# A change to a kernel

A Trainium2 kernel in raw Bass. Each change is traced through the code before it is run; then its result is given, and at the end why.

## The inputs

From the reference program:

~~~python
D_MODEL = 1024
BATCH = 1
SEQ = 1024
DEPTH = 1
DEC_BATCH = 1
DEC_SEQ = 32
PAST_LEN = 2048
CHUNK = 64
D_MIX = D_MODEL
D_MLSTM = D_MIX // 2
N_MLSTM_HEADS = 4
DH = D_MLSTM // N_MLSTM_HEADS
D_POOL = D_MIX - D_MLSTM
POOL_WINDOWS = (2, 4, 8, 16)
N_POOL_GROUPS = len(POOL_WINDOWS)
D_POOL_GROUP = D_POOL // N_POOL_GROUPS
POOL_STATE = max(POOL_WINDOWS) - 1
D_IN = 4 * D_MLSTM + 2 * N_MLSTM_HEADS + D_POOL
N_EXPERT_GROUPS = 4
EXPERTS_PER_GROUP = 4
N_EXPERTS = N_EXPERT_GROUPS * EXPERTS_PER_GROUP
TOP_K_INNER = 2
D_EXPERT = 512
EPS = 1e-6
M_INIT = -1e30
kernel_name = "hymba_mlstm_multipool_hiermoe_stream_step"
_drawn_inputs = setup_inputs
def setup_inputs(seed: int = 0) -> dict:
    key = jax.random.key(seed)
    ks = jax.random.split(key, 24)
    f32 = jnp.float32
    H = N_MLSTM_HEADS
    def nrm(k, shape, scale):
        return jax.random.normal(k, shape, f32) * scale
    b_gates = jnp.concatenate([nrm(ks[8], (DEPTH, H), 0.1),
                               jnp.linspace(3.0, 6.0, H, dtype=f32)[None, :] + nrm(ks[9], (DEPTH, H), 0.1)], axis=-1)
    return {
        'x_prompt': nrm(ks[0], (BATCH, SEQ, D_MODEL), 1.0),
        'x_sample': nrm(ks[1], (DEC_BATCH, DEC_SEQ, D_MODEL), 1.0),
        'state_mlstm_C': nrm(ks[2], (DEPTH, DEC_BATCH, H, DH, DH), 0.05),
        'state_mlstm_n': nrm(ks[3], (DEPTH, DEC_BATCH, H, DH), 0.05),
        'state_mlstm_m': nrm(ks[4], (DEPTH, DEC_BATCH, H), 1.0),
        'cache_pool': nrm(ks[5], (DEPTH, DEC_BATCH, POOL_STATE, D_POOL), 1.0),
        'norm1_g': 1.0 + nrm(ks[6], (DEPTH, D_MODEL), 0.02),
        'w_in': nrm(ks[7], (DEPTH, D_MODEL, D_IN), D_MODEL ** -0.5),
        'b_gates': b_gates,
        'mh_norm_g': 1.0 + nrm(ks[10], (DEPTH, D_MLSTM), 0.02),
        'pool_w': nrm(ks[11], (DEPTH, N_POOL_GROUPS, D_POOL_GROUP, D_POOL_GROUP), D_POOL_GROUP ** -0.5),
        'pool_scale': 1.0 + nrm(ks[12], (DEPTH, D_POOL), 0.1),
        'w_out': nrm(ks[13], (DEPTH, D_MIX, D_MODEL), D_MIX ** -0.5),
        'norm2_g': 1.0 + nrm(ks[14], (DEPTH, D_MODEL), 0.02),
        'w_router_group': nrm(ks[15], (DEPTH, D_MODEL, N_EXPERT_GROUPS), D_MODEL ** -0.5),
        'b_router_group': nrm(ks[16], (DEPTH, N_EXPERT_GROUPS), 0.01),
        'w_router_expert': nrm(ks[17], (DEPTH, D_MODEL, N_EXPERTS), D_MODEL ** -0.5),
        'b_router_expert': nrm(ks[18], (DEPTH, N_EXPERTS), 0.01),
        'w_gate': nrm(ks[19], (DEPTH, N_EXPERTS, D_MODEL, D_EXPERT), D_MODEL ** -0.5),
        'w_up': nrm(ks[20], (DEPTH, N_EXPERTS, D_MODEL, D_EXPERT), D_MODEL ** -0.5),
        'w_down': nrm(ks[21], (DEPTH, N_EXPERTS, D_EXPERT, D_MODEL), D_EXPERT ** -0.5),
        'norm_f_g': 1.0 + nrm(ks[22], (D_MODEL,), 0.02),
    }
def setup_inputs(seed=0):
    import zlib
    import numpy as np
    out = dict(_drawn_inputs(seed))
    spreads = {}
    factors = {'mh_norm_g': 3.517,
     'b_router_group': 5.02,
     'b_router_expert': 25.015,
     'norm_f_g': 8.017,
     'norm2_g': 3.296}
    for name, (base, spread) in spreads.items():
        noise = np.random.default_rng([zlib.crc32(name.encode()), seed]).standard_normal(out[name].shape)
        drawn = base * np.exp(spread * noise) if base else spread * noise
        out[name] = jnp.asarray(drawn.astype(out[name].dtype))
    for name, factor in factors.items():
        out[name] = (out[name] * factor).astype(out[name].dtype)
    return out
~~~

## The kernel

This version passes the check below. Parts that the changes do not touch are left out, as marked.

~~~python
import concourse.bass as bass
from concourse import mybir
from contextlib import ExitStack
def hymba_step(nc, x_prompt, x_sample, state_C, state_n, state_m, cache_pool, norm1_g, w_in, b_gates,
               mh_norm_g, pool_w, pool_scale, w_out, norm2_g, w_rg, b_rg, w_re, b_re,
               w_gate, w_up, w_down, norm_f_g,
               y_prompt, y_sample, C_prompt, n_prompt, m_prompt, pool_prompt,
               C_sample, n_sample, m_sample, pool_sample):
    F32, I32, U32 = mybir.dt.float32, mybir.dt.int32, mybir.dt.uint32
    ALU, ACT, AX = mybir.AluOpType, mybir.ActivationFunctionType, mybir.AxisListType
    P = 128
    D = x_prompt.shape[2]
    SEQ, DEC = x_prompt.shape[1], x_sample.shape[1]
    H, DH = state_C.shape[2], state_C.shape[3]
    DM = H * DH
    NG, GW = pool_w.shape[1], pool_w.shape[2]
    HIST = cache_pool.shape[2]
    DIN = w_in.shape[2]
    NE, FE = w_gate.shape[1], w_gate.shape[3]
    EG = w_rg.shape[2]
    EPG = NE // EG
    EPS = 1e-6
    M_INIT = -1e30
    KD = D // P
    KF = FE // P
    NT = SEQ // P + 1
    LAST = NT - 1
    DECP = 1
    TILE = [0, NT - 1] + list(range(1, NT - 1))
    ROWS = [DEC if t == DECP else P for t in range(NT)]
    START = [TILE[t] * P for t in range(NT)]
    PAIR = P + DEC
    TOK = SEQ + DEC
    V1 = DH + 1
    Q0, K0, V0, O0, G0, U0 = 0, DM, 2 * DM, 3 * DM, 4 * DM, 4 * DM + 2 * H
    NP, RP, NQ = 5, 30, 4
    BLOCK = NP * RP
    PIECE = D // NQ
    MAXB = -(-TOK // BLOCK)
    CAP = MAXB * BLOCK
    NB = NE + (2 * TOK - NE) // BLOCK
    TABLE = -(-(NE * CAP + 32 * NP) // P) * P
    NR = EG + NE
    YB = ((5, 0, 3), (6, 3, 6), (7, 6, 8))
    GB = (2, 3, 4, 0)
    KH, FH = KD // 2, KF // 2
    ids_d = nc.dram_tensor("ids_d", [TABLE, 1], I32).ap()
    h2_d = nc.dram_tensor("h2_d", [TOK, D], F32).ap()
    x1_d = nc.dram_tensor("x1_d", [TOK, D], F32).ap()
    YROWS = -(-NB * BLOCK // P) * P
    ye_d = nc.dram_tensor("ye_d", [YROWS, D], F32).ap()
    ctx = ExitStack()
    with ctx:
        def sb(name, shape, dt=F32):
            return ctx.enter_context(nc.sbuf_tensor(name, shape, dt))
        def sem(name):
            return ctx.enter_context(nc.semaphore(name))
        win = sb("win", [P, KD * DIN])
        win_v = win[:, :].rearrange("p (k n) -> p k n", k=KD)
# ... lines 60 to 71 left out
        sig = sb("sig", [P, 2, DM])
# ... lines 73 to 102 left out
        bgt = sb("bgt", [P, 2 * H])
# ... lines 104 to 109 left out
        sm = sb("sm", [P, 96])
# ... lines 111 to 120 left out
        HM = sb("HM", [P, P])
# ... lines 122 to 148 left out
        RING = 4
# ... lines 150 to 156 left out
        B = [ctx.enter_context(nc.psum_tensor(f"bank{i}", [P, 512], F32)) for i in range(8)]
        def bank(i, rows, a, b):
            return B[i][0:rows, 0:a * b].rearrange("p (a b) -> p a b", a=a)
        x_in = [sem(f"x_in{i}") for i in range(4)]
        names = ["win_v", "win_o", "win_q", "win_k", "win_gu", "wout_in", "g1_in", "ident_ready", "yslot_ready", "small_in", "ids_zeroed", "ye_zeroed",
                 "consts", "pool_step", "act_step", "dve_step",
                 "rs0", "xn_ready", "xT_done", "hT_ready", "v_done", "v_ready", "o_done", "eo_ready",
                 "sig_ready", "q_done", "q_ready", "k_done", "k_ready", "g_done", "gz_ready",
                 "gexp", "gu1", "gln", "gl_ready", "gT_done", "gT_read", "scan_ready", "hexp",
                 "hmT_done", "hmt_ready", "dec4_ready", "dec_done", "dcy_ready", "abc_done", "d_ready", "st_done",
                 "p_ready", "pt_ready", "kt_done", "kw_ready", "num_done", "upd_done", "nsb_ready",
                 "state_ready", "hv_ready", "hs0", "hm_ready", "hmt2_done", "mixa_ready", "u_done",
                 "u_ready", "dlt_ready", "pm_done", "mixb_ready", "out0_done", "out_done", "x1_ready", "rs20",
                 "xn2_ready", "x1_stored", "h2_stored", "h2T_done", "h2T_ready", "lo_done",
                 "lo_read", "rexp_in", "rexp", "route_ready", "rank_done", "rank_read", "slot_ready",
                 "scat0", "scat1", "hist_done", "hist_ready", "ul_ready", "ulT_done", "ul_out",
                 "stores", "table_ready"]
        S = {n: sem(n) for n in names}
# ... lines 175 to 183 left out
        mixed, fs0, yo_ready, back = sem("mixed"), sem("fs0"), sem("yo_ready"), sem("back")
        def hT_of(t, k):
            return hT[:, k, P:PAIR] if t == DECP else hT[:, k, 0:P]
        def m_before(t):
            return m0p[:, :] if t == 0 else m0s[:, :] if t == DECP else mfin[:, (TILE[t] - 1) % 2:(TILE[t] - 1) % 2 + 1]
        def m_after(t):
            c = 2 if t == DECP else TILE[t] % 2
            return mfin[:, c:c + 1]
        PAIRED = ((4, 0), (6, 1), (2, 5))
        def pair_of(which, t, n):
            b3, b1 = PAIRED[which]
            c0, c1 = (P, PAIR) if t == DECP else (0, P)
            return (B[b3][:, 0:3 * PAIR].rearrange("p (a b) -> p a b", a=3)[:, :, c0:c1] if n == 0
                    else B[b1][:, 0:PAIR].rearrange("p (a b) -> p a b", a=1)[:, :, c0:c1])
        def turn_a(t):
            return 2 + t % 2
        def turn_b(t):
            return 3 - t % 2
        def after(eng, name, count):
            eng.wait_ge(S[name], count)
        block = ctx.enter_context(nc.Block())
        SMALL = 14
        @block.sync
        def _(sp):
            def load_x(t):
                src = x_prompt[0, START[t]:START[t] + P, :] if t != DECP else x_sample[0, :, :]
                sp.dma_start(xbuf[0:ROWS[t], t % 4, :], src).then_inc(x_in[t % 4], 16)
            load_x(0)
            load_x(1)
            w_src = w_in[0, :, :].rearrange("(k p) n -> p k n", p=P)
            for c, name in ((V0, "win_v"), (O0, "win_o"), (Q0, "win_q"), (K0, "win_k")):
                sp.dma_start(win_v[:, :, c:c + DM], w_src[:, :, c:c + DM]).then_inc(S[name], 16)
            sp.dma_start(win_v[:, :, G0:DIN], w_src[:, :, G0:DIN]).then_inc(S["win_gu"], 16)
            after(sp, "small_in", 16 * SMALL)
            sp.dma_start(wout[:, :, :], w_out[0].rearrange("(k p) n -> p k n", p=P)).then_inc(S["wout_in"], 16)
            after(sp, "consts", 1)
            sp.dma_start(ids_d.rearrange("(p n) a -> p (n a)", p=P), zeros[:, :]).then_inc(S["ids_zeroed"], 16)
            load_x(2)
            load_x(3)
            def load_gate_up(e, half):
                for n, (dst, src) in enumerate(((wg, w_gate), (wu, w_up))):
                    sp.dma_start(dst[:, half * KH:(half + 1) * KH, :],
                                 src[0, bass.ds(e, 1), :, :].rearrange(
                                     "a (p k) f -> p (a k) f", p=P)[:, half * KH:(half + 1) * KH, :]
                                 ).then_inc(w_loaded[2 * half + n], 16)
            def load_down(e, half):
                sp.dma_start(wd[:, half * FH:(half + 1) * FH, :],
                             w_down[0, bass.ds(e, 1), :, :].rearrange(
                                 "a (k p) d -> p (a k) d", p=P)[:, half * FH:(half + 1) * FH, :]
                             ).then_inc(w_loaded[4 + half], 16)
            FILL = 4
            for t in range(NT):
                R = ROWS[t]
# ... lines 237 to 274 left out
            with sp.Fori(2, nblocks + 1) as j:
                e = sp.value_load(tabi[0:1, bass.ds(j - 1, 1)], min_val=0, max_val=NE - 1)
                for half in range(2):
                    sp.wait_ge(*((gu_half, j) if half == 0 else (gu_done, 4 * j)))
                    load_gate_up(e, half)
                for half in range(2):
                    sp.wait_ge(*((d0_used, j) if half == 0 else (dn_done, 3 * j)))
                    load_down(e, half)
            def store_y(t):
                R = ROWS[t]
                sp.wait_ge(yo_ready, t + 1)
                dst = y_prompt[0, START[t]:START[t] + R, :] if t != DECP else y_sample[0, :, :]
                sp.dma_start(dst, yo[t % 2][0:R, :]).then_inc(y_out[t % 2], 16)
# ... lines 288 to 293 left out
        def _(pool):
            step = [0]
            def link(ins):
                step[0] += 1
                ins.then_inc(S["pool_step"], 1)
                pool.wait_ge(S["pool_step"], step[0])
# ... lines 300 to 321 left out
            def carry_wait():
                g.tensor_tensor(pad[:, 1:2], pad[:, 0:1], pad[:, 0:1], ALU.mult).then_inc(carried, 1)
            def pool_mean(t):
                R = ROWS[t]
# ... lines 326 to 331 left out
                if t in (DECP, LAST):
                    g.tensor_copy(ulast[:, 1 if t == DECP else 0], cur[:, :, R:R + HIST]).then_inc(S["ul_ready"], 1)
                else:
                    link(g.tensor_copy(ulast[:, 0], cur[:, :, R:R + HIST]))
# ... lines 336 to 349 left out
            def causal(t):
                R = ROWS[t]
                after(pool, "p_ready", t + 1)
                g.affine_select(out=dexp[0:R, :, 0:R], in_=dexp[0:R, :, 0:R], compare_op=ALU.is_ge, fill=0.0,
                                base=0, pattern=[[0, H], [1, R]], channel_multiplier=-1).then_inc(S["pt_ready"], 1)
            def scatter(t):
                R = ROWS[t]
                after(pool, "slot_ready", t + 1)
                for n, name in enumerate(("scat0", "scat1")):
                    g.indirect_dma_start(out=ids_d, out_offset=bass.IndirectOffsetOnAxis(
                        ap=slots[0:R, n, t:t + 1].bitcast(U32), axis=0),
                        in_=tokid[0:R, TILE[t]:TILE[t] + 1], in_offset=None).then_inc(S[name], 16)
                    after(pool, name, 16 * (t + 1))
# ... lines 363 to 372 left out
            def gather_tokens():
                for c in range(NP):
                    g.indirect_dma_start(out=xg[:, c, :], out_offset=None, in_=h2_q,
                                         in_offset=bass.IndirectOffsetOnAxis(ap=idt[:, c:c + 1].bitcast(U32), axis=0)
                                         ).then_inc(gathered, 16)
            def load_ids(row):
                src = ids_d[bass.ds(row, 32 * NP), :].rearrange("(i a) o -> i (a o)", a=NP)
                pool.dma_start(idraw, src.unsqueeze(0).broadcast_to([NQ, 32, NP])).then_inc(ids_in, 16)
            def add_quarter():
                g.tensor_tensor(idt, idraw, qcol[:, :].broadcast_to([P, NP]), ALU.add).then_inc(carried, 1)
# ... lines 383 to 405 left out
            for t in range(NT):
                R = ROWS[t]
# ... lines 408 to 415 left out
        def _(act):
            step = [0]
            def link(ins):
                step[0] += 1
                ins.then_inc(S["act_step"], 1)
                act.wait_ge(S["act_step"], step[0])
            a = nc.scalar
            def rsqrt_start(src, rows, c, n, scale, done):
                link(a.activation(sm[0:rows, c:c + n], src, ACT.Ln, bias=epst[0:rows, :], scale=scale))
                a.activation(sm[0:rows, c + n:c + 2 * n], sm[0:rows, c:c + n], ACT.Exp, scale=-0.5).then_inc(S[done], 1)
            def norm_in(t):
                R = ROWS[t]
                act.wait_ge(x_in[t % 4], 16 * (t // 4 + 1))
                after(act, "xn_ready", t)
                after(act, "xT_done", t)
                link(a.activation(xn[0:R, :], xbuf[0:R, t % 4, :], ACT.Square, accum_out=sm[0:R, 0:1]))
                rsqrt_start(sm[0:R, 0:1], R, 1, 1, 1.0 / D, "rs0")
            def v_o(t):
                R, b = ROWS[t], t % 2
                after(act, "v_done", t + 1)
                a.activation(vaug[0:R, b, :, 0:DH], bank(turn_a(t), R, H, DH), ACT.Copy).then_inc(S["v_ready"], 1)
                after(act, "o_done", t + 1)
                if t >= 2:
                    after(act, "hm_ready", t - 1)
                a.activation(sig[0:R, b, :], B[turn_b(t)][0:R, :], ACT.Exp, scale=-1.0).then_inc(S["eo_ready"], 1)
            def decay_matrix(t):
                R = ROWS[t]
                after(act, "abc_done", t + 1)
                after(act, "hmt_ready", t + 1)
                after(act, "num_done", t)
                for h in range(H):
                    last = a.activation(dexp[0:R, h, 0:R], bank(4, R, H, R)[:, h], ACT.Exp, bias=hmt[0:R, h:h + 1])
                last.then_inc(S["d_ready"], 1)
            def route_exps(t):
                R = ROWS[t]
                after(act, "rexp_in", t + 1)
                a.activation(rt[0:R, 24:28], rt[0:R, 20:24], ACT.Exp, accum_out=rt[0:R, 28:29])
                a.activation(rt[0:R, 30:31], rt[0:R, 29:30], ACT.Exp).then_inc(S["rexp"], 1)
            def q_k_pair():
                for which, (dst, name, scale) in enumerate(((qT, "q", 1.0), (kT, "k", DH ** -0.5))):
                    after(act, name + "_done", 2)
                    for t in (0, DECP):
                        R, b = ROWS[t], t % 2
                        a.activation(dst[:, b, 0:3, 0:R], pair_of(which, t, 0), ACT.Copy, scale=scale)
                        a.activation(dst[:, b, 3:4, 0:R], pair_of(which, t, 1), ACT.Copy, scale=scale
                                     ).then_inc(S[name + "_ready"], 1)
            def u_pair():
                after(act, "u_done", 2)
                for t in (0, DECP):
                    R, b = ROWS[t], t % 2
                    a.activation(ubuf[:, b, 0:3, HIST:HIST + R], pair_of(2, t, 0), ACT.Copy)
                    a.activation(ubuf[:, b, 3:4, HIST:HIST + R], pair_of(2, t, 1), ACT.Copy).then_inc(S["u_ready"], 1)
            def q_k(t):
                R, b = ROWS[t], t % 2
                after(act, "q_done", t + 1)
                a.activation(qT[:, b, :, 0:R], bank(turn_a(t), P, H, R), ACT.Copy).then_inc(S["q_ready"], 1)
                after(act, "k_done", t + 1)
                a.activation(kT[:, b, :, 0:R], bank(turn_b(t), P, H, R), ACT.Copy, scale=DH ** -0.5).then_inc(S["k_ready"], 1)
            def gates_u(t):
                R, b = ROWS[t], t % 2
                after(act, "gz_ready", t + 1)
                a.activation(sm[0:R, 60:64], sm[0:R, 56:60], ACT.Exp, scale=-1.0).then_inc(S["gexp"], 1)
                after(act, "gu1", t + 1)
                a.activation(sm[0:R, 68:72], sm[0:R, 64:68], ACT.Ln).then_inc(S["gln"], 1)
                if t == 0:
                    u_pair()
                if t <= DECP:
                    return
                after(act, "u_done", t + 1)
                after(act, "dlt_ready", t)
                a.activation(ubuf[:, b, :, HIST:HIST + R], bank(turn_a(t), P, NG, R), ACT.Copy).then_inc(S["u_ready"], 1)
            def head_norm(t):
                R = ROWS[t]
                after(act, "hv_ready", t + 1)
                for h in range(H):
                    link(a.activation(nsb[0:R, h, 0:DH], isb[0:R, h, 0:DH], ACT.Square, accum_out=sm[0:R, 16 + h:17 + h]))
                rsqrt_start(sm[0:R, 16:20], R, 20, H, 1.0 / DH, "hs0")
            def head_exps(t):
                R = ROWS[t]
                mprev = m_before(t)
                after(act, "scan_ready", t + 1)
                a.activation(HM[32:32 + H, 0:R], A4[:, 0:R], ACT.Exp, bias=mprev)
                a.activation(HM[64:64 + H, 0:R], mrun[:, t % 2, 0:R], ACT.Exp, scale=-1.0)
                a.activation(HM[96:96 + H, 0:R], HM[0:H, 0:R], ACT.Exp, bias=A4[:, R - 1:R])
                a.activation(dec1[:, :], A4[:, R - 1:R], ACT.Exp, bias=mprev).then_inc(S["hexp"], 1)
            def mix_a(t):
                R = ROWS[t]
                after(act, "hmt2_done", t + 1)
                a.activation(mixT[:, 0:H, 0:R], bank(4, P, H, R), ACT.Copy).then_inc(S["mixa_ready"], 1)
            def norm_2(t):
                R = ROWS[t]
                after(act, "x1_ready", 2 * t + 2)
                after(act, "xn2_ready", t)
                after(act, "h2_stored", 16 * t)
                after(act, "h2T_done", t)
                link(a.activation(xn2[0:R, :], xbuf[0:R, t % 4, :], ACT.Square, accum_out=sm[0:R, 8:9]))
                rsqrt_start(sm[0:R, 8:9], R, 9, 1, 1.0 / D, "rs20")
            def small(dst, src):
                act.dma_start(dst, src, allow_slow_non_contiguous=True).then_inc(S["small_in"], 16)
# ... lines 515 to 560 left out
            with act.Fori(1, nblocks + 1) as j:
                for f in range(KF):
                    act.wait_ge(gu_done, 4 * j + (f + 1))
                    act.wait_ge(hid_ready, 4 * j + max(f - 1, 0))
                    a.activation(sgl[:, f % 2, :], B[GB[f]][:, 0:BLOCK], ACT.Silu).then_inc(silu_ready, 1)
                act.wait_ge(y_ready, 3 * j + 3)
# ... lines 567 to 570 left out
            for t in range(NT):
                R = ROWS[t]
# ... lines 573 to 577 left out
                link(a.activation(sm[0:R, c + 1:c + 2], sm[0:R, c:c + 1], ACT.Ln, bias=epst[0:R, :], scale=1.0 / D))
                a.activation(sm[0:R, c + 2:c + 3], sm[0:R, c + 1:c + 2], ACT.Exp, scale=-0.5).then_inc(fs0, 1)
        @block.vector
        def _(dve):
            step = [0]
            def link(ins):
                step[0] += 1
                ins.then_inc(S["dve_step"], 1)
                dve.wait_ge(S["dve_step"], step[0])
            v = nc.vector
            def wide(x, shape):
                return x.unsqueeze(2).broadcast_to(shape)
            def newton(rows, ss, y0, c, n, scale):
                t1, t2 = sm[0:rows, c:c + n], sm[0:rows, c + n:c + 2 * n]
                link(v.tensor_scalar(t1, ss, scale, EPS, ALU.mult, ALU.add))
                link(v.tensor_tensor(t2, y0, y0, ALU.mult))
                link(v.tensor_tensor(t2, t2, t1, ALU.mult))
                link(v.tensor_scalar(t2, t2, -0.5, 1.5, ALU.mult, ALU.add))
                link(v.tensor_tensor(t1, t2, y0, ALU.mult))
                return t1
            def norm_x(t):
                R = ROWS[t]
                after(dve, "rs0", t + 1)
                r = newton(R, sm[0:R, 0:1], sm[0:R, 2:3], 3, 1, 1.0 / D)
                after(dve, "xT_done", t)
                v.tensor_scalar(xn[0:R, :], xbuf[0:R, t % 4, :], r, None, ALU.mult).then_inc(S["xn_ready"], 1)
            def h_evac(t):
                R = ROWS[t]
                after(dve, "xT_done", t + 1)
                if t != DECP:
                    after(dve, "u_done", t)
                c = P if t == DECP else 0
                for n in range(2):
                    last = v.tensor_tensor(hT[:, 4 * n:4 * n + 4, c:c + R], bank(n, P, 4, R),
                                           wide(g1[:, 4 * n:4 * n + 4], [P, 4, R]), ALU.mult)
                last.then_inc(S["hT_ready"], 1)
            def h2_evac(t):
                R = ROWS[t]
                after(dve, "h2T_done", t + 1)
                after(dve, "lo_done", t)
                for n in range(2):
                    last = v.tensor_tensor(h2T[:, 4 * n:4 * n + 4, 0:R], bank(n, P, 4, R),
                                           wide(g2[:, 4 * n:4 * n + 4], [P, 4, R]), ALU.mult)
                last.then_inc(S["h2T_ready"], 1)
            def sigmoid_o(t):
                R, b = ROWS[t], t % 2
                after(dve, "eo_ready", t + 1)
                link(v.tensor_scalar(sig[0:R, b, :], sig[0:R, b, :], 1.0, None, ALU.add))
                link(v.reciprocal(sig[0:R, b, :], sig[0:R, b, :]))
                link(v.tensor_tensor(sig[0:R, b, :], sig[0:R, b, :], mhg[0:R, :], ALU.mult))
            def mix_start(t):
                R = ROWS[t]
                after(dve, "hmT_done", t + 1)
                after(dve, "d_ready", t)
                v.tensor_copy(hmt[0:R, :], B[7][0:R, 0:P]).then_inc(S["hmt_ready"], 1)
                after(dve, "dec_done", t + 1)
                v.tensor_copy(dcy[:, :], B[0][:, 0:H]).then_inc(S["dcy_ready"], 1)
                after(dve, "kt_done", t + 1)
                dve.wait_ge(S["hmt_ready"], t + 1)
                v.tensor_tensor(kw[0:R, :, :], bank(6, R, H, DH), wide(hmt[0:R, 96:96 + H], [R, H, DH]),
                                ALU.mult).then_inc(S["kw_ready"], 1)
# ... lines 639 to 641 left out
            def logits(t):
                R = ROWS[t]
                after(dve, "lo_done", t + 1)
                v.tensor_tensor(rt[0:R, 0:NR], B[7][0:R, 0:NR], brt[0:R, :], ALU.add).then_inc(S["lo_read"], 1)
                dve.wait_ge(S["lo_read"], t + 1)
            def first_max(R, src, mx, onehot, tmp):
                link(v.tensor_reduce(out=mx, in_=src, axis=AX.X, op=ALU.max))
                link(v.tensor_tensor(tmp, src, mx.broadcast_to([R, 4]), ALU.is_equal))
                link(v.scalar_tensor_tensor(out=tmp, in0=tmp, scalar=-8.0, in1=iof[0:R, 0:4], op0=ALU.mult, op1=ALU.add))
                link(v.tensor_reduce(out=rt[0:R, 159:160], in_=tmp, axis=AX.X, op=ALU.min))
                link(v.tensor_tensor(onehot, tmp, rt[0:R, 159:160].broadcast_to([R, 4]), ALU.is_equal))
            def routing(t):
                R = ROWS[t]
# ... lines 655 to 679 left out
            def places(t):
                R = ROWS[t]
                after(dve, "rank_done", t + 1)
                place = rt[0:R, 80:96]
                link(v.tensor_tensor(place, B[7][0:R, 0:NE], cnt[0:R, :], ALU.add))
                link(v.tensor_tensor(place, place, ecap[0:R, :], ALU.add))
                v.tensor_tensor(cnt[:, :], B[7][:, NE:2 * NE], cnt[:, :], ALU.add).then_inc(S["rank_read"], 1)
                for n in range(2):
                    link(v.tensor_tensor(rt[0:R, 96 + 16 * n:112 + 16 * n], oh[0:R, t, n, :], place, ALU.mult))
                    link(v.tensor_reduce(out=slotf[0:R, n, t:t + 1], in_=rt[0:R, 96 + 16 * n:112 + 16 * n], axis=AX.X, op=ALU.add))
                v.tensor_copy(slots[0:R, :, t:t + 1], slotf[0:R, :, t:t + 1]).then_inc(S["slot_ready"], 1)
            def numerators(t):
                R = ROWS[t]
# ... lines 693 to 699 left out
                v.tensor_tensor(nsb[0:R, 3:4, :], h3[:, 1:2], isb[0:R, 3:4, :], ALU.add).then_inc(S["nsb_ready"], 1)
                st = Cs if t == DECP else Cp
                for h in range(H):
                    src = B[6][:, 2 * V1:3 * V1] if h == 3 else bank(1, P, 3, V1)[:, h]
                    last = v.scalar_tensor_tensor(out=st[:, h, :], in0=st[:, h, :], scalar=dcy[:, h:h + 1], in1=src,
                                                  op0=ALU.mult, op1=ALU.add)
                last.then_inc(S["state_ready"], 1)
            def gate_logs(t):
                R = ROWS[t]
                gz, az, e, u, lnu = (sm[0:R, c:c + n] for c, n in ((48, 8), (56, 4), (60, 4), (64, 4), (68, 4)))
                nd, ru = sm[0:R, 72:76], sm[0:R, 76:80]
                z = gz[:, H:2 * H]
                after(dve, "g_done", t + 1)
                link(v.tensor_tensor(gz, B[7][0:R, 0:2 * H], bgt[0:R, :], ALU.add))
                v.scalar_tensor_tensor(out=az, in0=z, scalar=-1.0, in1=z, op0=ALU.mult, op1=ALU.max).then_inc(S["gz_ready"], 1)
                after(dve, "gT_done", t)
                link(v.tensor_copy(glg[0:R, 0:H], gz[:, 0:H]))
                after(dve, "gexp", t + 1)
                v.tensor_scalar(u, e, 1.0, None, ALU.add).then_inc(S["gu1"], 1)
                dve.wait_ge(S["gu1"], t + 1)
                link(v.scalar_tensor_tensor(out=nd, in0=u, scalar=1.0, in1=e, op0=ALU.subtract, op1=ALU.subtract))
                link(v.reciprocal(ru, u))
                link(v.tensor_tensor(nd, nd, ru, ALU.mult))
                after(dve, "gln", t + 1)
                link(v.tensor_tensor(nd, lnu, nd, ALU.subtract))
                v.scalar_tensor_tensor(out=glg[0:R, H:2 * H], in0=z, scalar=0.0, in1=nd, op0=ALU.min,
                                       op1=ALU.subtract).then_inc(S["gl_ready"], 1)
            def head_out(t):
                R, b = ROWS[t], t % 2
                den = sm[0:R, 88:92]
                dve.wait_ge(S["nsb_ready"], t + 1)
                raw = nsb[0:R, :, DH:V1]
                link(v.scalar_tensor_tensor(out=den.unsqueeze(2), in0=raw, scalar=-1.0, in1=raw, op0=ALU.mult, op1=ALU.max))
                link(v.tensor_tensor(den, den, hmt[0:R, 64:64 + H], ALU.max))
                link(v.reciprocal(den, den))
                v.tensor_tensor(isb[0:R, :, 0:DH], nsb[0:R, :, 0:DH], wide(den, [R, H, DH]), ALU.mult).then_inc(S["hv_ready"], 1)
                after(dve, "hs0", t + 1)
                r = newton(R, sm[0:R, 16:20], sm[0:R, 24:28], 28, H, 1.0 / DH)
                link(v.tensor_tensor(isb[0:R, :, 0:DH], isb[0:R, :, 0:DH], wide(r, [R, H, DH]), ALU.mult))
                v.tensor_tensor(isb[0:R, :, 0:DH], isb[0:R, :, 0:DH], sig[0:R, b, :].rearrange("p (h d) -> p h d", h=H),
                                ALU.mult).then_inc(S["hm_ready"], 1)
            def scans(t):
# ... lines 742 to 758 left out
            def mix_b(t):
                R = ROWS[t]
                after(dve, "pm_done", t + 1)
                after(dve, "out_done", t)
                v.tensor_tensor(mixT[:, H:H + NG, 0:R], bank(0, P, NG, R), wide(psc[:, :], [P, NG, R]),
                                ALU.mult).then_inc(S["mixb_ready"], 1)
            def residual(t):
                R = ROWS[t]
                for n, (name, b) in enumerate((("out0_done", turn_a(t)), ("out_done", turn_b(t)))):
                    after(dve, name, t + 1)
                    v.tensor_tensor(xbuf[0:R, t % 4, 512 * n:512 * n + 512], B[b][0:R, :],
                                    xbuf[0:R, t % 4, 512 * n:512 * n + 512], ALU.add).then_inc(S["x1_ready"], 1)
                after(dve, "rs20", t + 1)
                r = newton(R, sm[0:R, 8:9], sm[0:R, 10:11], 11, 1, 1.0 / D)
                after(dve, "h2_stored", 16 * t)
                after(dve, "h2T_done", t)
                v.tensor_scalar(xn2[0:R, :], xbuf[0:R, t % 4, :], r, None, ALU.mult).then_inc(S["xn2_ready"], 1)
# ... lines 776 to 785 left out
            for n in range(NG):
                link(v.tensor_scalar(inv0[:, n, :], iof[:, 1:17], float(2 << n), None, ALU.min))
            link(v.reciprocal(inv0[:, :, :], inv0[:, :, :]))
            after(dve, "small_in", 16 * SMALL)
            for i in range(NT + 2):
                if i + 1 < NT:
                    norm_x(i + 1)
                if i + 1 == DECP:
                    h_evac(DECP)
                if 2 <= i:
                    h2_evac(i - 2)
                if 2 <= i:
                    logits(i - 2)
                if 1 <= i <= NT:
                    mix_start(i - 1)
                if 2 <= i:
                    routing(i - 2)
                    places(i - 2)
# ... lines 804 to 825 left out
            NJ = NB + 1
            dve.wait_ge(S["rank_read"], NT)
            nb, ci, bs = (tabs[:, c * NE:(c + 1) * NE] for c in range(3))
            big = tabs[:, 3 * NE:3 * NE + NE * MAXB].rearrange("p (e k) -> p e k", e=NE)
# ... lines 830 to 853 left out
            def gather_turn(j):
                dve.wait_ge(gathered, 16 * NP * j)
                v.transpose(xgT.rearrange("p k a i -> p a k i"), xg.rearrange("p a (i k) -> p a k i", k=KD)).then_inc(xt_raw, 1)
                dve.wait_ge(xt_raw, j)
                flat = xgT.rearrange("p k a i -> p k (a i)")
                v.tensor_tensor(flat, flat, wide(g2m[:, :], [P, KD, NP * 32]), ALU.mult).then_inc(gx_ready, 1)
            def y_window(b, n):
                at = B[b][:, 0:n * BLOCK]
                return bass.AP(at.tensor, at.offset, [list(at.ap[0]), [BLOCK, n], [RP, NP], [1, 32]])
# ... lines 863 to 883 left out
            def combine(t):
                R = ROWS[t]
                for n, src in enumerate((ya, yb)):
                    dve.wait_ge(yrows[n][t % RING], 16 * (t // RING + 1))
                    for q in range(NQ):
                        xq = xa[t][0:R, :].rearrange("p (m q i) -> p m q i", m=KD, q=NQ)[:, :, q, :]
                        yq = src[t % RING][0:R, q * PIECE:(q + 1) * PIECE].rearrange("p (m i) -> p m i", m=KD)
                        last = v.scalar_tensor_tensor(out=xq, in0=yq, scalar=gates[0:R, n, t:t + 1], in1=xq,
                                                      op0=ALU.mult, op1=ALU.add)
                    last.then_inc(mixed, 1)
                    dve.wait_ge(mixed, 2 * t + n + 1)
            def norm_out(t):
                R, b, c = ROWS[t], t % 2, 8 * (t % 2)
                dve.wait_ge(fs0, t + 1)
                r = newton(R, sm[0:R, c:c + 1], sm[0:R, c + 2:c + 3], c + 3, 1, 1.0 / D)
                if t >= 2:
                    dve.wait_ge(y_out[b], 16 * (t // 2))
                v.scalar_tensor_tensor(out=yo[b][0:R, :], in0=xa[t][0:R, :], scalar=r, in1=nfg[0:R, :],
                                       op0=ALU.mult, op1=ALU.mult).then_inc(yo_ready, 1)
# ... lines 903 to 909 left out
        def _(pe):
            def mm(out, lhsT, rhs, first=True, last=True):
                return nc.tensor.matmul(out, lhsT, rhs, start=first, stop=last)
            def transposed(b, src, rows, name, n=4, sems=S):
                for k in range(n):
                    ins = nc.tensor.transpose(bank(b, P, n, rows)[:, k], src[:, k * P:(k + 1) * P], ident[0:rows, 0:rows])
                if name:
                    ins.then_inc(S[name], 1)
            def x_transposes(t):
                R = ROWS[t]
                after(pe, "xn_ready", t + 1)
                if t >= 1:
                    after(pe, "dcy_ready", t - 1)
                    after(pe, "mixb_ready", t - 1)
                transposed(0, xn[0:R, 0:512], R, None)
                after(pe, "state_ready", max(t - 1, 0))
                transposed(1, xn[0:R, 512:1024], R, "xT_done")
            def h2_transposes(t):
                R = ROWS[t]
                after(pe, "xn2_ready", t + 1)
                after(pe, "hT_ready", min(t + 3, NT))
                after(pe, "mixb_ready", t + 1)
                after(pe, "state_ready", t + 1)
                transposed(0, xn2[0:R, 0:512], R, None)
                transposed(1, xn2[0:R, 512:1024], R, "h2T_done")
            def rows_by(b, t, c, w, name):
                R = ROWS[t]
                for k in range(KD):
                    last = mm(B[b][0:R, 0:w], hT_of(t, k), win_v[:, k, c:c + w], k == 0, k == KD - 1)
                last.then_inc(S[name], 1)
            def cols_by(b, t, c, name):
                R = ROWS[t]
                for n in range(4):
                    for k in range(KD):
                        last = mm(bank(b, P, 4, R)[:, n], win_v[:, k, c + n * P:c + (n + 1) * P], hT[:, k, 0:R],
                                  k == 0, k == KD - 1)
                last.then_inc(S[name], 1)
            def cols_by_pair(which, c, name):
                for n in range(4):
                    out = B[PAIRED[which][0]][:, n * PAIR:(n + 1) * PAIR] if n < 3 else B[PAIRED[which][1]][:, 0:PAIR]
                    for k in range(KD):
                        last = mm(out, win_v[:, k, c + n * P:c + (n + 1) * P], hT[:, k, :], k == 0, k == KD - 1)
                last.then_inc(S[name], 2)
            def mix_start(t):
                R, b = ROWS[t], t % 2
                if t == 0:
                    after(pe, "q_ready", 2)
                    after(pe, "k_ready", 2)
                    after(pe, "u_ready", 2)
                after(pe, "hexp", t + 1)
                after(pe, "lo_read", max(t, 0))
                nc.tensor.transpose(B[7][0:R, 0:P], HM[:, 0:R], ident[:, :]).then_inc(S["hmT_done"], 1)
                after(pe, "mixa_ready", t)
                for h in range(H):
                    last = mm(bank(4, R, H, R)[:, h], sel[:, h, 0:R], A4[:, 0:R])
                last.then_inc(S["abc_done"], 1)
                after(pe, "dec4_ready", t + 1)
                after(pe, "h2T_ready", t)
                after(pe, "hT_ready", min(t + 2, NT))
                after(pe, "mixb_ready", t)
                mm(B[0][:, 0:H], ones[0:H, :], dec4[:, :]).then_inc(S["dec_done"], 1)
                after(pe, "hist_ready", 1)
                after(pe, "k_ready", t + 1)
                after(pe, "nsb_ready", t)
                for h in range(H):
                    last = mm(bank(5, R, H, R)[:, h], kT[:, b, h, 0:R], qT[:, b, h, 0:R])
                last.then_inc(S["st_done"], 1)
                after(pe, "state_ready", t)
# ... lines 978 to 980 left out
            def mix_sums(t):
# ... lines 982 to 986 left out
                for h in range(H):
                    mm(h3[0:R, 0] if h == 3 else bank(4, R, 3, V1)[:, h], qT[:, b, h, 0:R], st[:, h, :])
                after(pe, "pt_ready", t + 1)
                for h in range(H):
                    last = mm(h3[0:R, 1] if h == 3 else bank(5, R, 3, V1)[:, h], dexp[0:R, h, 0:R], vaug[0:R, b, h, :])
                last.then_inc(S["num_done"], 1)
                after(pe, "h2T_ready", t)
                for h in range(H):
                    last = mm(h3[:, 2] if h == 3 else bank(1, P, 3, V1)[:, h], kw[0:R, h, :], vaug[0:R, b, h, :])
                last.then_inc(S["upd_done"], 1)
            def gates_u(t):
                after(pe, "rank_read", max(t - 1, 0))
                after(pe, "hmt_ready", t)
                rows_by(7, t, G0, 2 * H, "g_done")
                if t == 0:
                    cols_by_pair(2, U0, "u_done")
                if t <= DECP:
                    return
                after(pe, "q_ready", t + 1)
                cols_by(turn_a(t), t, U0, "u_done")
            def gate_transposes(t):
                R = ROWS[t]
                after(pe, "gl_ready", t + 1)
                for n in range(2):
                    last = nc.tensor.transpose(B[7][0:H, n * P:n * P + R], glg[0:R, n * H:(n + 1) * H], ident[0:R, 0:R])
                last.then_inc(S["gT_done"], 1)
            def pool_mix(t):
                R = ROWS[t]
                after(pe, "dlt_ready", t + 1)
                after(pe, "dcy_ready", t + 1)
                for n in range(NG):
                    last = mm(bank(0, P, NG, R)[:, n], poolw[:, n, :], dlt[:, n, 0:R])
                last.then_inc(S["pm_done"], 1)
            def out_of_pool(t, i):
                R = ROWS[t]
                after(pe, "mixb_ready", t + 1)
                after(pe, "k_ready", min(i + 1, NT))
                if i == DECP:
                    after(pe, "v_ready", 2)
# ... lines 1026 to 1033 left out
            def head_transposes(t):
                R = ROWS[t]
                after(pe, "hm_ready", t + 1)
                after(pe, "nsb_ready", t + 1)
                for h in range(H):
                    last = nc.tensor.transpose(bank(4, P, H, R)[:, h], isb[0:R, h, 0:DH], ident[0:R, 0:R])
                last.then_inc(S["hmt2_done"], 1)
            def out_of_heads(t):
                R = ROWS[t]
                after(pe, "mixa_ready", t + 1)
                for n, (b, name) in enumerate(((turn_a(t), "out0_done"), (turn_b(t), "out_done"))):
                    for k in range(H):
                        last = mm(B[b][0:R, :], mixT[:, k, 0:R], wout[:, k, 512 * n:512 * n + 512], False, k == H - 1)
                    last.then_inc(S[name], 1)
            def router(t):
                R = ROWS[t]
                after(pe, "h2T_ready", t + 1)
                after(pe, "gT_read", min(t + 2, NT))
                after(pe, "rank_read", t)
                after(pe, "hmt_ready", min(t + 1, NT))
                for k in range(KD):
                    last = mm(B[7][0:R, 0:NR], h2T[:, k, 0:R], wr[:, k, :], k == 0, k == KD - 1)
                last.then_inc(S["lo_done"], 1)
            def ranks(t):
                R = ROWS[t]
                after(pe, "route_ready", t + 1)
                after(pe, "hmt_ready", min(t + 2, NT))
                mm(B[7][0:R, 0:NE], ustrict[0:R, 0:R], oh[0:R, t, 2, :])
                mm(B[7][:, NE:2 * NE], ones[0:R, :], oh[0:R, t, 2, :]).then_inc(S["rank_done"], 1)
            after(pe, "ident_ready", 1)
            x_transposes(0)
            for i in range(NT + 2):
                if i < NT:
                    after(pe, "hT_ready", i + 1)
                    after(pe, "k_ready", i)
                    after(pe, "x1_ready", max(2 * i - 3, 0))
                    after(pe, "win_v", 16)
                    if i == 1:
                        after(pe, "hist_ready", 1)
                    rows_by(turn_a(i), i, V0, DM, "v_done")
                if i == 0:
                    x_transposes(DECP)
                if 2 <= i:
                    h2_transposes(i - 2)
                if i < NT:
                    after(pe, "win_o", 16)
                    after(pe, "u_ready", 2 if i == 1 else i)
                    after(pe, "x1_ready", 2 * max(i - 1, 0))
                    rows_by(turn_b(i), i, O0, DM, "o_done")
                if 2 <= i:
                    router(i - 2)
                if 1 <= i <= NT:
                    mix_start(i - 1)
                if i == 0:
                    after(pe, "hT_ready", 2)
                    after(pe, "win_q", 16)
                    cols_by_pair(0, Q0, "q_done")
                    after(pe, "win_k", 16)
                    cols_by_pair(1, K0, "k_done")
                    after(pe, "v_ready", 1)
                    after(pe, "eo_ready", 1)
                if DECP < i < NT:
                    after(pe, "win_q", 16)
# ... lines 1097 to 1167 left out
_INS = ['x_prompt', 'x_sample', 'state_mlstm_C', 'state_mlstm_n', 'state_mlstm_m', 'cache_pool', 'norm1_g', 'w_in',
        'b_gates', 'mh_norm_g', 'pool_w', 'pool_scale', 'w_out', 'norm2_g', 'w_router_group', 'b_router_group',
        'w_router_expert', 'b_router_expert', 'w_gate', 'w_up', 'w_down', 'norm_f_g']
def kernel(**inputs):
# ... lines 1172 to 1177 left out
    for name in _INS:
        a = _np.ascontiguousarray(inputs[name])
        arrays[f"in_{name}"] = a
        args.append(nc.dram_tensor(f"in_{name}", a.shape, _mybir.dt.from_np(a.dtype), kind="ExternalInput").ap())
# ... lines 1182 to 1187 left out
    for i, shape in enumerate(shapes):
        args.append(nc.dram_tensor(f"out_{i}", shape, _mybir.dt.float32, kind="ExternalOutput").ap())
# ... lines 1190 to 1193 left out
~~~

## The check

Each version is built for the chip and then run in the instruction-level simulator with its race detector on. The run must end, and the outputs must be finite and agree with the reference within bounds. A version can fail by a data race, a semaphore race, a deadlock, NaN or inf, wrong values, a read of memory that it has not written, or a refusal by the build. The simulator fills memory that was never written with NaN and refuses most reads of bytes that still belong to an earlier tile.

## Change 1, to the kernel above

~~~diff
--- before.py
+++ after.py
@@ -161,7 +161,7 @@
         names = ["win_v", "win_o", "win_q", "win_k", "win_gu", "wout_in", "g1_in", "ident_ready", "yslot_ready", "small_in", "ids_zeroed", "ye_zeroed",
                  "consts", "pool_step", "act_step", "dve_step",
                  "rs0", "xn_ready", "xT_done", "hT_ready", "v_done", "v_ready", "o_done", "eo_ready",
-                 "sig_ready", "q_done", "q_ready", "k_done", "k_ready", "g_done", "gz_ready",
+                 "sig_ready", "q_done", "q_ready", "k_done", "k_ready", "g_read", "gz_ready",
                  "gexp", "gu1", "gln", "gl_ready", "gT_done", "gT_read", "scan_ready", "hexp",
                  "hmT_done", "hmt_ready", "dec4_ready", "dec_done", "dcy_ready", "abc_done", "d_ready", "st_done",
                  "p_ready", "pt_ready", "kt_done", "kw_ready", "num_done", "upd_done", "nsb_ready",
@@ -199,6 +199,9 @@
             return 2 + t % 2
         def turn_b(t):
             return 3 - t % 2
+        OG = (DM + 2 * H) // 2
+        def turn_g(t):
+            return 7 if t == 0 else 4
         def after(eng, name, count):
             eng.wait_ge(S[name], count)
         block = ctx.enter_context(nc.Block())
@@ -212,8 +215,9 @@
             load_x(1)
             w_src = w_in[0, :, :].rearrange("(k p) n -> p k n", p=P)
             for c, name in ((V0, "win_v"), (O0, "win_o"), (Q0, "win_q"), (K0, "win_k")):
-                sp.dma_start(win_v[:, :, c:c + DM], w_src[:, :, c:c + DM]).then_inc(S[name], 16)
-            sp.dma_start(win_v[:, :, G0:DIN], w_src[:, :, G0:DIN]).then_inc(S["win_gu"], 16)
+                w = U0 - O0 if c == O0 else DM
+                sp.dma_start(win_v[:, :, c:c + w], w_src[:, :, c:c + w]).then_inc(S[name], 16)
+            sp.dma_start(win_v[:, :, U0:DIN], w_src[:, :, U0:DIN]).then_inc(S["win_gu"], 16)
             after(sp, "small_in", 16 * SMALL)
             sp.dma_start(wout[:, :, :], w_out[0].rearrange("(k p) n -> p k n", p=P)).then_inc(S["wout_in"], 16)
             after(sp, "consts", 1)
@@ -437,7 +441,9 @@
                 after(act, "o_done", t + 1)
                 if t >= 2:
                     after(act, "hm_ready", t - 1)
-                a.activation(sig[0:R, b, :], B[turn_b(t)][0:R, :], ACT.Exp, scale=-1.0).then_inc(S["eo_ready"], 1)
+                a.activation(sig[0:R, b, 0:OG], B[turn_b(t)][0:R, 0:OG], ACT.Exp, scale=-1.0)
+                a.activation(sig[0:R, b, OG:DM], B[turn_g(t)][0:R, 0:DM - OG], ACT.Exp, scale=-1.0
+                             ).then_inc(S["eo_ready"], 1)
             def decay_matrix(t):
                 R = ROWS[t]
                 after(act, "abc_done", t + 1)
@@ -709,8 +715,6 @@
                 gz, az, e, u, lnu = (sm[0:R, c:c + n] for c, n in ((48, 8), (56, 4), (60, 4), (64, 4), (68, 4)))
                 nd, ru = sm[0:R, 72:76], sm[0:R, 76:80]
                 z = gz[:, H:2 * H]
-                after(dve, "g_done", t + 1)
-                link(v.tensor_tensor(gz, B[7][0:R, 0:2 * H], bgt[0:R, :], ALU.add))
                 v.scalar_tensor_tensor(out=az, in0=z, scalar=-1.0, in1=z, op0=ALU.mult, op1=ALU.max).then_inc(S["gz_ready"], 1)
                 after(dve, "gT_done", t)
                 link(v.tensor_copy(glg[0:R, 0:H], gz[:, 0:H]))
@@ -724,6 +728,11 @@
                 link(v.tensor_tensor(nd, lnu, nd, ALU.subtract))
                 v.scalar_tensor_tensor(out=glg[0:R, H:2 * H], in0=z, scalar=0.0, in1=nd, op0=ALU.min,
                                        op1=ALU.subtract).then_inc(S["gl_ready"], 1)
+            def gate_read(t):
+                R = ROWS[t]
+                after(dve, "eo_ready", t + 1)
+                v.tensor_tensor(sm[0:R, 48:56], B[turn_g(t)][0:R, DM - OG:OG], bgt[0:R, :], ALU.add).then_inc(S["g_read"], 1)
+                dve.wait_ge(S["g_read"], t + 1)
             def head_out(t):
                 R, b = ROWS[t], t % 2
                 den = sm[0:R, 88:92]
@@ -794,6 +803,8 @@
                     h_evac(DECP)
                 if 2 <= i:
                     h2_evac(i - 2)
+                if i < NT:
+                    gate_read(i)
                 if 2 <= i:
                     logits(i - 2)
                 if 1 <= i <= NT:
@@ -937,6 +948,17 @@
                 for k in range(KD):
                     last = mm(B[b][0:R, 0:w], hT_of(t, k), win_v[:, k, c:c + w], k == 0, k == KD - 1)
                 last.then_inc(S[name], 1)
+            def o_and_gates(t):
+                R = ROWS[t]
+                for k in range(KD):
+                    mm(B[turn_b(t)][0:R, 0:OG], hT_of(t, k), win_v[:, k, O0:O0 + OG], k == 0, k == KD - 1)
+                if t >= 2:
+                    after(pe, "mixa_ready", t - 1)
+                elif t == 1:
+                    after(pe, "q_ready", 2)
+                for k in range(KD):
+                    last = mm(B[turn_g(t)][0:R, 0:OG], hT_of(t, k), win_v[:, k, O0 + OG:U0], k == 0, k == KD - 1)
+                last.then_inc(S["o_done"], 1)
             def cols_by(b, t, c, name):
                 R = ROWS[t]
                 for n in range(4):
@@ -960,6 +982,8 @@
                 after(pe, "lo_read", max(t, 0))
                 nc.tensor.transpose(B[7][0:R, 0:P], HM[:, 0:R], ident[:, :]).then_inc(S["hmT_done"], 1)
                 after(pe, "mixa_ready", t)
+                after(pe, "eo_ready", min(t + 2, NT))
+                after(pe, "g_read", min(t + 2, NT))
                 for h in range(H):
                     last = mm(bank(4, R, H, R)[:, h], sel[:, h, 0:R], A4[:, 0:R])
                 last.then_inc(S["abc_done"], 1)
@@ -995,9 +1019,6 @@
                     last = mm(h3[:, 2] if h == 3 else bank(1, P, 3, V1)[:, h], kw[0:R, h, :], vaug[0:R, b, h, :])
                 last.then_inc(S["upd_done"], 1)
             def gates_u(t):
-                after(pe, "rank_read", max(t - 1, 0))
-                after(pe, "hmt_ready", t)
-                rows_by(7, t, G0, 2 * H, "g_done")
                 if t == 0:
                     cols_by_pair(2, U0, "u_done")
                 if t <= DECP:
@@ -1007,6 +1028,8 @@
             def gate_transposes(t):
                 R = ROWS[t]
                 after(pe, "gl_ready", t + 1)
+                after(pe, "rank_read", max(t - 1, 0))
+                after(pe, "hmt_ready", t)
                 for n in range(2):
                     last = nc.tensor.transpose(B[7][0:H, n * P:n * P + R], glg[0:R, n * H:(n + 1) * H], ident[0:R, 0:R])
                 last.then_inc(S["gT_done"], 1)
@@ -1079,7 +1102,7 @@
                     after(pe, "win_o", 16)
                     after(pe, "u_ready", 2 if i == 1 else i)
                     after(pe, "x1_ready", 2 * max(i - 1, 0))
-                    rows_by(turn_b(i), i, O0, DM, "o_done")
+                    o_and_gates(i)
                 if 2 <= i:
                     router(i - 2)
                 if 1 <= i <= NT:
~~~

### Trace

1. The diff, in order.
   - Names: `g_done` becomes `g_read`.
   - `OG` = (512+8)/2 = 260; `turn_g(t)` is bank 7 for t=0, else bank 4.
   - SP loads: `win_o` covers O0:U0 (520 columns), `win_gu` covers U0:DIN (512).
   - ACT `v_o`: one Exp becomes two, from banks `turn_b` and `turn_g`, with `eo_ready` on the second.
   - DVE `gate_logs`: the `g_done` wait and the PSUM add go.
   - DVE `gate_read`: new, writes sm[48:56], increments `g_read`, called at each i < NT.
   - PE `o_and_gates`: new, two groups of 260 columns.
   - PE `mix_start`: two added waits before bank 4 is written.
   - PE `gates_u`: loses two waits and the bank 7 product; `gate_transposes` gains those waits.
   - PE loop: `o_and_gates(i)` replaces `rows_by(turn_b(i), ...)`.

2. Do the columns line up? The second group reads `win_v[:, k, O0 + OG:U0]`, O0+260 to O0+520, width 260. Its outputs 0:252 are O columns 260..511, and 252:260 are the eight gate columns. ACT reads `0:DM - OG` = 0:252 into sig 260:512, and DVE reads `DM - OG:OG` = 252:260. Each output is 1040 bytes, inside a 2 KiB bank. The first group gives sig 0:260. All lands correctly.

3. Are the weights there? The loop waits `win_o` 16 before `o_and_gates`, and this DMA now includes G0:U0. U columns are still covered by `win_gu`, whose PE wait is in left-out lines; its bytes for U are unchanged. The two DMAs cover 520+512 columns with no gap.

4. Can the two groups harm each other's accumulation? They lie in different banks: t=0 in 3 and 7, t=1 in 2 and 4, t=2 in 3 and 4. The `first_mm` of the second clears only its own bank's bits. Each group starts at k=0 and stops at k=7.

5. Is bank 7 free at t=0? Printed PE order before it is `x_transposes(0)` into banks 0 and 1, v(0) into bank 2, and `x_transposes(1)` into 0 and 1. The next printed bank 7 writer is `gate_transposes(0)`, after `gl_ready` 1. DVE reaches that increment after `gate_read(0)`, which waits `eo_ready` 1, hence after ACT's read too. Both readers precede the overwrite.

6. Is bank 4 free at t=1? At i=0 `cols_by_pair(0, ...)` fills bank 4, and ACT reads it for both rows t=0 and t=1. `o_and_gates(1)` waits `q_ready` 2, reached by the last Copy of the q pair. `mix_start(0)` comes after `o_and_gates(1)` in PE order, so it has not used bank 4 yet.

7. Is bank 4 free for t=2, a middle t, and the last t=8? At t=2 the wait is `mixa_ready` 1, ACT's read of `head_transposes(0)`. Have those transposes been issued by then? Before the call PE waits `x1_ready` 2, i.e. both halves of `residual(0)`, the second needing `out_done` 1 from `out_of_heads(0)`, itself behind `mixa_ready` 1. So turn 0's bank 4 work is complete. For t=5 the numbers are `x1_ready` 8 and `mixa_ready` 4; for t=8, 14 and 7. Numerator reads by DVE precede the transposes through `nsb_ready`.

8. Who overwrites bank 4 next? `mix_start(i-1)` writes abc, now after `eo_ready` and `g_read` at min(t+2, NT). With t=0 both are 2, with t=4 both are 6, with t=8 both are min(10,9)=9. These counts mean ACT and DVE have finished `turn_g(i)`. At t=8 no tenth increment is demanded.

9. Do ACT and DVE collide in one bank? The Trainium skill's PSUM page makes any two engines in one bank and quadrant at once an error, disjoint columns included. `gate_read` waits `eo_ready` t+1, raised by ACT's second Exp, so DVE starts after that read. The first Exp is in another bank and ahead in ACT's strict FIFO, as the tensor-engine page states. PE is held until `g_read` before bank 4 and, for bank 7, until `gl_ready`.

10. Can the added waits close a cycle? DVE at i waits in `gate_read(i)` for `v_o(i)`, which needs `o_done` i+1 and `hm_ready` i-1. `hm_ready` i-1 is `head_out(i-2)`. `o_and_gates(i)` needs `h2_transposes(i-2)`, which needs `xn2_ready` i-1. But DVE's `h2_evac(i-2)` already waits `h2T_done` i-1 ahead of `gate_read(i)`, so the residual is earlier in DVE order. `hT_ready` i+1 for `h_evac(i)` and the states of turn i-2 are needed by that same h2 transpose, so they too precede `gate_read(i)`. PE's v and o for i do not need DVE's `logits(i-2)`, `mix_start(i-1)` or `routing(i-2)`.

11. Can ACT stand before `v_o(i)` on something behind the new waits? If `decay_matrix(i-1)` or `route_exps(i-2)` came first on ACT, it would need `abc_done` or `rexp_in`, both now behind `eo_ready` i+1, and a cycle would follow. ACT's loop is in left-out lines. The printed definitions run `norm_in`, `v_o`, `decay_matrix`, `route_exps`, then `q_k`, consistent with `v_o` first but no proof. This remains the open point. At i=0, PE v(0), `x_transposes(1)`, `o_and_gates(0)` meet DVE `norm_x(1)`, `h_evac(1)`, `gate_read(0)` with no dependence on later DVE work.

12. Are the moved bank 7 waits adequate? `gates_u` lost `rank_read` t-1 and `hmt_ready` t with its write. The remaining writer, `gate_transposes(t)`, now has them: t=2 waits 1 and 2, t=8 waits 7 and 8. These cover `places(t-2)` and the hmt copy of `mix_start(t-1)`. `router` keeps `gT_read`, `rank_read` and `hmt_ready` waits against its own predecessors. Logits are covered by `lo_read` in `mix_start`, which precedes the gates in PE order.

13. Who writes gz before `gate_logs` reads it? `gate_read(t)` writes sm[48:56] and DVE waits `g_read` t+1 at once. `gate_logs` must feed scans(t), which feeds `head_exps(t)` and then `mix_start(t)` at iteration t+1, so its place is between `gate_read(t)` and DVE's `mix_start(t)`. Could another op use sm[48:56] in between? Printed users are 0:6, 8:14, 16:36, 56:80 and 88:92. Scans has left-out lines. The old turn's last z read raises `gl_ready`; its transposes and scans precede the next turn. `bgt` is covered by DVE's `small_in` wait before the loop.

14. Does the hT source survive the earlier gate product? Gates are now read before u. From t=2 on `h_evac(t+1)` waits `u_done` t+1, and PE completes matmuls in order, so the gate reads precede it; tile 0's columns are first overwritten by `h_evac(2)`, which waits `u_done` 2. For t=1 the source is columns P:PAIR, outside what tiles 2 to 8 overwrite.

15. Is sig reused safely? Both Exps sit behind `hm_ready` t-1, so the turn t-2 product has read that half. `sigmoid_o` waits `eo_ready` after both pieces. The waits on `eo_ready` that guard bank reuse now imply both reads. The operands are fp32 PSUM to SBUF, with one PSUM tensor in `gate_read`, as legal for DVE.

16. Forecast: no fault follows from the printed lines. The riskiest new access is the O/gate tail in bank 4 between the q/head users and abc; it is closed ahead by `after(pe, "q_ready", 2)` or `mixa_ready` t-1, and behind by `after(pe, "g_read", min(t + 2, NT))`. What remains is the unseen ACT order, where a deadlock would be the form of failure. A pass is the likelier result.

Verdict before the run: it passes the check (chance of passing: 86 in 100).

### Result

The version passed the check. It also gave the right result on a Trainium2 chip.

## Why change 1 passed

A near version failed with a data race:

~~~text
PsumBankConflict: PSUM bank conflict (core 0): Activation READ(bank7) and the earlier DVE READ(bank7) both use PSUM bank 7, partitions 0-31, and nothing orders them: the earlier instruction is DVE instruction #28 and engine Activation is only synchronized with DVE instructions through #25.
Prior Instruction I-1534 : DVE TensorTensor wait:S[o_done]>=1 out=[dt.float32@sm_set+48:[[96, 128], [1, 8]]] in=[dt.float32@bank7_set+252:[[512, 128], [1, 8]], dt.float32@bgt_set:[[8, 128], [1, 8]]] op=AluOpType.add  update:S[g_read]++1
[cut]
~~~

From that version to this one:

~~~diff
--- before.py
+++ after.py
@@ -731,5 +731,5 @@
             def gate_read(t):
                 R = ROWS[t]
-                after(dve, "o_done", t + 1)
+                after(dve, "eo_ready", t + 1)
                 v.tensor_tensor(sm[0:R, 48:56], B[turn_g(t)][0:R, DM - OG:OG], bgt[0:R, :], ALU.add).then_inc(S["g_read"], 1)
                 dve.wait_ge(S["g_read"], t + 1)
~~~

The split tail puts O columns 260..511 and the eight gate columns in one bank: bank 7 at t=0, bank 4 afterwards. ACT reads `B[turn_g(t)][0:R, 0:DM - OG]` and DVE reads `B[turn_g(t)][0:R, DM - OG:OG]`. The Trainium skill's PSUM page makes two different engines in one bank and quadrant at once a collision, even for two reads of disjoint columns. That is the rule that decides the case.

The near version waited `after(dve, "o_done", t + 1)`. ACT's Exps also start on `o_done`, so both readers were released by the same PE increment. Its message names DVE's `TensorTensor` with `wait:S[o_done]>=1` reading `bank7_set+252`, and an unordered Activation READ of bank 7. That activation is likely the second Exp of `v_o(0)`; its instruction is cut.

Here `after(dve, "eo_ready", t + 1)` waits for the increment carried by the second Exp itself, so DVE starts after ACT's read completes. On the other side, PE waits for both readers: `mix_start` waits `eo_ready` and `g_read` at `min(t + 2, NT)` before refilling bank 4, and bank 7 is rewritten by `gate_transposes(0)` only behind `gl_ready`. The chip run gave the right result. The near version on a chip: not run.

The trace in hindsight. Step 9 decided it: it took the two-reader collision rule and closed it with the `eo_ready` wait, which is exactly what the near version lacked. Step 8's counts recount correctly: 2, 6 and 9.

Step 13 is false in its list "0:6, 8:14": the printed users reach only 0:5 and 8:13, since the last one-column `newton` temporaries are columns 4 and 12. Columns 48:56 stay clear of them either way.

Step 11 rested on left-out ACT lines and guessed from the order of definitions, which does not fix call order. The pass settles that no such deadlock occurs. Step 13's placement of `gate_logs` and its use of `scans` also rested on left-out lines; the passing run shows no fault there.

To carry over. When a matmul output is widened so that one PSUM bank feeds two engines, check that the second reader waits on the first reader's completion and not merely on the matmul, even if both only read disjoint columns. Then check that the next PE write to that bank waits for both.
